# A change to a kernel

A Trainium2 kernel in raw Bass. Each change is traced through the code before it is run; then its result is given, and at the end why.

## The inputs

From the reference program:

~~~python
D_MODEL = 2048
BATCH = 1
SEQ = 128
DEPTH = 2
DEC_BATCH = 1
DEC_SEQ = 128
PAST_LEN = 128
GRID_W = 64
N_MIXERS = 2
N_HEADS = 16
HEAD_DIM = D_MODEL // N_HEADS
NA_ROWS_MAX = 8
NA_COLS = 16
RPB_R = 2 * NA_ROWS_MAX - 1
RPB_C = 2 * NA_COLS - 1
S5_CH = 16
S5_GROUPS = D_MODEL // S5_CH
S5_P = 64
Q_BLOCK = 128
EPS = 1e-6
DT_MIN = 0.001
DT_MAX = 0.1
kernel_name = "hybrid_na_s5_prefix_denoise_step"
_drawn_inputs = setup_inputs
def setup_inputs(seed: int = 0) -> dict:
    key = jax.random.key(seed)
    ks = jax.random.split(key, 32)
    f32 = jnp.float32
    d = D_MODEL
    sd = d ** -0.5
    def nrm(k, shape, s=1.0):
        return jax.random.normal(k, shape, f32) * s
    n_idx = jnp.arange(S5_P, dtype=f32)
    return {
        "x_prompt": nrm(ks[0], (BATCH, SEQ, d)),
        "x_sample": nrm(ks[1], (DEC_BATCH, DEC_SEQ, d)),
        "cache_l0_k": nrm(ks[2], (DEC_BATCH, PAST_LEN, N_HEADS, HEAD_DIM)),
        "cache_l0_v": nrm(ks[3], (DEC_BATCH, PAST_LEN, N_HEADS, HEAD_DIM)),
        "state_l1_s5": nrm(ks[4], (DEC_BATCH, 2, 2, S5_GROUPS, S5_P), 0.5),
        "c": nrm(ks[5], (DEC_BATCH, d)),
        "c_ctx": nrm(ks[6], (d,)),
        "l0_norm_g": 1.0 + nrm(ks[7], (d,), 0.1),
        "l0_w_ada": nrm(ks[8], (d, 3 * d), 0.5 * sd),
        "l0_b_ada": nrm(ks[9], (3 * d,), 0.01),
        "l0_w_in": nrm(ks[10], (d, 4 * d), sd),
        "l0_rpb": nrm(ks[11], (N_HEADS, RPB_R, RPB_C), 0.1),
        "l0_w_out": nrm(ks[12], (d, d), sd),
        "l1_norm_g": 1.0 + nrm(ks[13], (d,), 0.1),
        "l1_w_ada": nrm(ks[14], (d, 3 * d), 0.5 * sd),
        "l1_b_ada": nrm(ks[15], (3 * d,), 0.01),
        "l1_w_in": nrm(ks[16], (d, 2 * d), sd),
        "l1_a_re": -0.5 + nrm(ks[17], (2, S5_GROUPS, S5_P), 0.01),
        "l1_a_im": jnp.pi * n_idx + nrm(ks[18], (2, S5_GROUPS, S5_P), 0.01),
        "l1_log_dt": jax.random.uniform(ks[19], (2, S5_GROUPS), f32,
                                        minval=math.log(DT_MIN), maxval=math.log(DT_MAX)),
        "l1_b_re": nrm(ks[20], (2, S5_GROUPS, S5_P, S5_CH), (2.0 * S5_CH) ** -0.5),
        "l1_b_im": nrm(ks[21], (2, S5_GROUPS, S5_P, S5_CH), (2.0 * S5_CH) ** -0.5),
        "l1_c_re": nrm(ks[22], (2, S5_GROUPS, S5_CH, S5_P), (2.0 * S5_P) ** -0.5),
        "l1_c_im": nrm(ks[23], (2, S5_GROUPS, S5_CH, S5_P), (2.0 * S5_P) ** -0.5),
        "l1_d": nrm(ks[24], (d,)),
        "l1_w_glu": nrm(ks[25], (d, d), sd),
        "l1_b_glu": nrm(ks[26], (d,), 0.01),
        "l1_w_out": nrm(ks[27], (d, d), sd),
        "final_norm_g": 1.0 + nrm(ks[28], (d,), 0.1),
    }
def setup_inputs(seed=0):
    import zlib
    import numpy as np
    out = dict(_drawn_inputs(seed))
    spreads = {}
    factors = {'cache_l0_k': 2.937,
     'l0_b_ada': 4.257,
     'l0_rpb': 64.0,
     'l1_b_ada': 3.047,
     'l1_a_re': 20.615,
     'l1_b_glu': 64.0,
     'l1_c_re': 3.219,
     'l1_c_im': 3.234}
    for name, (base, spread) in spreads.items():
        noise = np.random.default_rng([zlib.crc32(name.encode()), seed]).standard_normal(out[name].shape)
        drawn = base * np.exp(spread * noise) if base else spread * noise
        out[name] = __import__('jax').numpy.asarray(drawn.astype(out[name].dtype))
    for name, factor in factors.items():
        out[name] = (out[name] * factor).astype(out[name].dtype)
    return out
~~~

## The kernel

This version passes the check below. Parts that the changes do not touch are left out, as marked.

~~~python
import math
from contextlib import ExitStack
import concourse.bass as bass
from concourse import mybir
import numpy as np
F32 = mybir.dt.float32
F32R = mybir.dt.float32r
ALU = mybir.AluOpType
ACT = mybir.ActivationFunctionType
AX = mybir.AxisListType.X
P = 128
D = 2048
KT = D // P
NS = 2
BN = 512
CK = 4
NCK = KT // CK
NH = 16
HB = BN // P
EPS = 1e-6
QSCALE = float(P) ** -0.5
GRID_W, NA_COLS, NA_ROWS = 64, 16, 8
NEG = -1e30
S5G, S5P, S5C = 128, 64, 16
CH = 4
NCH = P // CH
M2 = NS * NCH
NW = 4
NR = 16
GW = 2 * NR
NDL = 2 * CH - 1
NQ = 4 * NW
GQ = 2 * NR // 4
B_IN0, B_OUT0, B_IN1, B_GLU, B_OUT1, B_END = 0, 16, 20, 28, 32, 36
A_EARLY = 8
UB = 2 * NCK
NU = B_END * UB
AHEAD = 3
TG = KT // 2
STAGES = (B_IN0, B_OUT0, B_IN1, B_GLU, B_OUT1)
def table_units(n):
    if n < 3:
        return ((3, 8, 6, 10, 10), (11, 15, 15, 19, 20), (17, 21, 20, 27, 28))[n]
    if n < 12:
        steps = ((1, 5, 4, 8, 9), (10, 14, 13, 17, 18), (17, 21, 20, 27, 28))[n % 3]
        return tuple(UB * 4 * (n // 3) + u for u in steps)
    steps = ((2, 6, 5, 9, 10), (8, 12, 11, 15, 16), (16, 20, 19, 22, 23), (22, 27, 25, 29, 30))[n - 12]
    return tuple(UB * B_OUT0 + u for u in steps)
ROUND = 1.5 * 2.0 ** 23
TWO_PI_HI = 6.28125
TWO_PI_LO = 2 * math.pi - TWO_PI_HI
def ada_beside(b):
    if 2 <= b < 14:
        return (12, 8, 9, 10, 13, 11, 14, 15, 16, 17, 18, 19)[b - 2]
    if B_OUT0 <= b < B_OUT0 + 4:
        return 20 + b - B_OUT0
    return None
B_TURNS = B_GLU
ORDER_AT = tuple(UB * (B_IN1 + 1 + w) + 4 for w in range(NW))
U_AT = tuple(x + 2 for x in ORDER_AT)
TICK, TICKS2, PER_UNIT = 1.11, 1.85, 2.8
def scan_plan():
    sums, starts, ends, ticks = [U_AT[0] + 2, U_AT[1] + 2, None, None], [None] * NW, [None] * NW, {}
    done, room = [0] * NW, 0.0
    for k in range(sums[0], UB * B_END):
        room = min(room + PER_UNIT, 2 * PER_UNIT)
        while True:
            due = [w for w in range(NW) if sums[w] is not None and k >= sums[w] + 4 and done[w] < NCH]
            cost = TICKS2 if len(due) == 2 else TICK
            if not due or room < cost:
                break
            room -= cost
            ticks.setdefault(k, []).append([(w, done[w]) for w in due])
            for w in due:
                starts[w] = k if done[w] == 0 else starts[w]
                done[w] += 1
                if done[w] == NCH:
                    ends[w] = k + 1
                    if w + 2 < NW:
                        sums[w + 2] = k + 2
        room = 0.0 if not due else room
    return tuple(sums), tuple(ends), ticks
S_AT, HY_AT, SCAN = scan_plan()
Y_AT = tuple(x + (4, 4, 3, 4)[w] for w, x in enumerate(HY_AT))
X_AT = ((), tuple(UB * B_OUT0 + u for u in (-4, -2, -1, 1, 1, 2, 3, 4)),
        tuple(UB * B_IN1 + u for u in (0, 0, 0, 1, 2, 3, 4, 5)),
        tuple(UB * B_TURNS + u for u in (-5, -4, -2, 2, 10, 11, 17, 18)),
        tuple(UB * B_OUT1 + u for u in (-6, -5, -4, -3, -2, -1, 3, 4)))
X_BANK = ((5, 6, 5, 6, 5, 6, 5, 6), (4, 4, 7, 7, 5, 6, 7, 5), (6, 7, 5, 6, 7, 5, 6, 7), (5, 7, 4, 7, 7, 7, 7, 7),
          (7, 5, 6, 7, 5, 6, 7, 5))
YZ_AT = (230, 231, 236, 241)
BT_FROM = 84
def place(k):
    for first, n in ((B_IN0, 2), (B_TURNS, 3)):
        j = k - UB * first
        if 0 <= j < n * UB:
            return first + j // 2 % n, 2 * (j // (2 * n)) + j % 2
    return k // UB, k % UB
def w_slot(g):
    if g < 6:
        return g % 2, g // 2 + 1
    return (g % 4, g // 4 + 2) if g % 4 < 2 else (g % 4, 8 + (g - 6) // 4 + 1)
def c_slot(n):
    return (n % 2, n // 2 + 1) if n < 8 else (n % 4, n // 4 + (3 if n % 4 < 2 else -1))
def s5_at(starts, n, k):
    return next(((w, k - x) for w, x in enumerate(starts) if 0 <= k - x < n), None)
def quarters_at(starts, k):
    return [(w, q) for w, x in enumerate(starts) for q in range(4) if x + (q // 2 if w == NW - 1 else q) == k]
def outputs_at(k):
    return [(w, k - x) for w, x in enumerate(Y_AT) if 0 <= k - x < 4]
def ahead(k):
    return [(i, g) for i, units in enumerate(X_AT) for g, x in enumerate(units) if x == k]
def tiles_gone(i, g):
    same = [x for x in range(g) if X_BANK[i][x] == X_BANK[i][g]]
    return TG * i + same[-1] + 1 if same else 0
def q_at(hb):
    return (1, 3) if hb else (2, 1)
def k_at(hb):
    return (2, 3) if hb else (2, 2)
def splits_at(k):
    last = UB * (B_END - 1)
    if k < last - 2:
        return (k + 4,)
    return {last - 2: (last + 2, last + 3), last - 1: (last + 4, last + 5), last: (last + 6, last + 7)}.get(k, ())
def acc_bank(b):
    return 4 if b == B_TURNS + 2 else 2 * ((b + (b > B_TURNS + 2)) % 2)
def x_bank(n):
    return X_BANK[n // TG][n % TG]
def is_gate(a):
    return a % 12 >= 8
def fins(b):
    return sum(ada_beside(x) is not None for x in range(b))
def fin_bank(b):
    return 4 if b == B_IN1 else 7
def fin_at(b):
    return 4 if b == B_IN1 else 3 if b % 4 == 3 and b < B_OUT0 else 2
def ada_slot(b):
    return (ada_order(b) - 1) % 2
def ada_order(b):
    return sum(ada_beside(x) is not None for x in range(b))
def build(nc, d):
    with ExitStack() as ctx:
        K = 1024
        def at(name, shape, off, dt=F32):
            return nc.alloc_sbuf_tensor_at(name, shape, dt, offset=16512 + off)
        def sem(name):
            return ctx.enter_context(nc.semaphore(name))
# ... lines 148 to 154 left out
        X = at("X", [P, NS, D], 112 * K)
        gate = at("gate", [P, NS, D], 128 * K)
        WA = at("WA", [P, NS, D], 144 * K)
# ... lines 158 to 197 left out
        btab = at("btab", [P, 4, 4, 2, P], 48 * K)
        ctab = [at(f"ctab{i}", [P, 2, CH, GQ, S5C], x) for i, x in enumerate((64 * K, 68 * K, ar, ar + 4 * K))]
        kd = at("kd", [P, NR, CH * S5C], 72 * K)
        t12 = at("t12", [P, 2, 2, 2, 2 * GW], 76 * K)
        sb = at("sb", [P, 2, NCH, 2, 2 * GW], 112 * K)
        ub = [at(f"ub{i}", [P, NS, BN], (148 + 8 * i) * K) for i in range(2)]
        utf = at("utf", [P, NW, NR, M2], ar)
        hy = [at(f"hy{i}", [P, 2, 8, NCH, NS], x) for i, x in enumerate((ar + 16 * K, ar + 20 * K, ar + 24 * K, m + 8 * K))]
        u2p = at("u2p", [P, 8, 2 * CH * S5C], ar + 24 * K)
        h0 = at("h0", [P, NW, 2, 2 * GW], ar + 28 * K)
        fs = at("fs", [P, 2, S5G], ar + 30 * K)
        fso = at("fso", [P, 2, P], ar + 24 * K)
        u2 = at("u2", [P, CH, 2, P], m + 8 * K)
        ys = at("ys", [P, CH, NR * S5C], m + 12 * K)
        Y = at("Y", [P, NS, D], 48 * K)
        bglu = at("bglu", [P, D], ar)
        gfin = at("gfin", [P, D], ar + 8 * K)
        tg = at("tg", [P, 4, BN], ar + 16 * K)
        ps = ctx.enter_context(nc.psum_tensor("ps", [P, 8, BN], F32))
        band_d = nc.dram_tensor("band_scratch", (NW, 4, 4, 2, S5C, NDL * S5C), F32).ap()
        bt_d = nc.dram_tensor("btab_scratch", (NW, P, NR * 2 * P), F32).ap()
        ct_d = nc.dram_tensor("ctab_scratch", (NW, P, 4, 2 * CH * GQ * S5C), F32).ap()
        u_d = nc.dram_tensor("u_scratch", (NS * P, D), F32).ap()
        x_keep = nc.dram_tensor("x_keep", (P, NS * D), F32).ap()
        gate_d = nc.dram_tensor("gate_rows", (2, NS * D), F32).ap()
        y_d = nc.dram_tensor("y_scratch", (NS * P, D), F32).ap()
# ... lines 224 to 226 left out
        s_araw = [sem(f"araw_in{i}") for i in range(2)]
        s_hi, s_lo, s_wused = sem("w_hi"), sem("w_lo"), sem("w_used")
        s_ada0, s_ada1 = sem("ada_early_used"), sem("ada_used")
        s_cz, s_cond, s_adasb = sem("cond_zero"), sem("cond_ready"), sem("ada_sb")
# ... lines 231 to 244 left out
        s_qT, s_qTsb, s_kT, s_kTsb = sem("qT_pe"), sem("qT_sb"), sem("kT_pe"), sem("kT_sb")
        s_sc, s_sub, s_prob = sem("scores"), sem("scores_shifted"), sem("probs")
        s_pT, s_pTsb, s_pv, s_og = sem("pT_pe"), sem("pT_sb"), sem("pv"), sem("gated_o")
        s_x2in, s_stat, s_rstd = sem("x_again"), sem("square_sums"), sem("rstd")
        s_xn, s_xnv, s_xg, s_finA = sem("x_normed"), sem("x_normed_dve"), sem("x_times_g"), sem("final_act")
        s_ubout = [sem(f"u_stored{i}") for i in range(2)]
        s_u2, s_u2p = sem("u2_in"), sem("u2_ordered")
        s_uT, s_uTsb = sem("uT_pe"), sem("uT_sb")
        s_bt = [sem(f"btab_in{i}") for i in range(4)]
        s_kept, s_back = sem("x_kept"), sem("x_back")
        s_hyf, s_factors = sem("hy_forward"), sem("scan_factors")
        s_ct = [sem(f"ctab_in{i}") for i in range(4)]
        s_kd, s_h0, s_tact = sem("kd_in"), sem("h0_in"), sem("t_affine_act")
        s_S, s_Ssb = sem("S_pe"), sem("S_sb")
        s_scan, s_hy, s_hyb, s_y, s_ysb = sem("scan"), sem("hy"), sem("hy_backward"), sem("y_pe"), sem("y_sb")
        s_yout, s_yin = sem("y_stored"), [sem(f"y_in{i}") for i in range(NW)]
        s_yz, s_last, s_first = sem("y_times_z"), sem("last_streams"), sem("first_stream_out")
        s_fsT, s_fso = sem("fin_T"), sem("fin_sb")
        s_mag = sem("s5_mag")
        s_vec, s_gsig, s_g = sem("vectors_in"), sem("glu_sig"), sem("gated_y")
        s_x2, s_fin, s_out, s_stout = sem("x2"), sem("final"), sem("y_out"), sem("state_out")
        block = ctx.enter_context(nc.Block())
        def entering(w, q):
            xs = slice(16 * q, 16 * q + 16)
            first = h0[:, w, :, xs].rearrange("p i (x s) -> p i x s", s=NS)
            src = sb[:, w % 2, 0:NCH - 1, :, xs].rearrange("p k i (x s) -> p i x k s", s=NS)
            return hy[q], first, src
        def wait_evacuated(eng, b):
            if b < B_OUT0:
                eng.wait_ge(s_evA, NS * (b + 1))
            elif b < B_IN1:
                eng.wait_ge(s_evV, NS * (b - B_OUT0 + 1))
            elif b < B_GLU:
                eng.wait_ge(s_evA, NS * (B_OUT0 + b - B_IN1 + 1))
            else:
                eng.wait_ge(s_evV, NS * (B_IN1 - B_OUT0 + b - B_GLU + 1))
        def whi_at(k):
            first = UB * (B_END - 1)
            return whi_l[:, k - first] if first <= k < first + 4 else whi[:, k % 4]
        def early_bank(c, half):
            return (4, 0)[half] if c == 0 else 4
        def early_slot(e):
            i = e % 4
            return (raw[:, 2 + i], s_raw[2 + i]) if i < 2 else (araw[:, i - 2], s_araw[i - 2])
        def chain(eng, s):
            n = [0]
            def mark(ins):
                n[0] += 1
                ins.then_inc(s, 1)
                eng.wait_ge(s, n[0])
            return mark
        @block.sync
        def _(sp):
            sp.dma_start(condT[:], d["condT"]).then_inc(s_condin, 16)
            def b_table_quarter(n):
                if n == 0:
                    for half in range(2):
                        sp.wait_ge(s_bsout[half], 16 * NQ)
                    sp.wait_ge(s_ctout, 16 * NQ)
                    sp.wait_ge(s_bandout, 128 * NW)
                if n >= 4:
                    sp.wait_ge(s_S, n - 3)
                sp.dma_start(btab[:, n % 4].rearrange("p r i c -> p (r i c)"),
                             bt_d[n // 4, :, n % 4 * 4 * 2 * P:(n % 4 + 1) * 4 * 2 * P]).then_inc(s_bt[n % 4], 16)
            def store_u(w):
                for st in range(NS):
                    sp.wait_ge(s_evA, NS * (B_OUT0 + w) + st + 1)
                    sp.dma_start(u_d[st * P:(st + 1) * P, w * BN:(w + 1) * BN], ub[w % 2][:, st]).then_inc(s_ubout[w % 2], 16)
            def load_u(w):
                sp.wait_ge(s_ubout[w % 2], 32 * (w // 2 + 1))
                if w == 0:
                    sp.wait_ge(s_adaout, fins(B_END))
                else:
                    sp.wait_ge(s_u2p, 2 * w)
                for gh in range(2):
                    for st in range(NS):
                        src = u_d[st * P:(st + 1) * P, w * BN:(w + 1) * BN]
                        sp.dma_start(u2[gh * M2 + st:(gh + 1) * M2:NS],
                                     src.rearrange("(k t) (e g c) -> k t e g c", t=CH, e=2, g=2)[:, :, :, gh]).then_inc(s_u2, 16)
            for g in range(B_END * NCK):
# ... lines 325 to 334 left out
                if 2 <= g < 6:
                    sp.wait_ge(s_wused, 2 * (g - 1))
                elif 6 <= g < 8:
                    sp.wait_ge(s_ada0, A_EARLY * NCK - 3 + g - 6)
                elif g >= 8:
                    sp.wait_ge(s_wused, 2 * (g - 3))
                slot = w_slot(g)[0]
                sp.dma_start(raw[:, slot], d["w"][b, :, c]).then_inc(s_raw[slot], 16)
# ... lines 343 to 364 left out
        def _(pool):
# ... lines 366 to 374 left out
            def b_inputs(n):
                a = apw[:, :, :, n * GQ:(n + 1) * GQ]
                pool.dma_start(par[:, 0:2], d["par"][n, :, 0:2]).then_inc(s_parb, 16)
                pool.wait_ge(s_pow, 1)
                seq(nc.gpsimd.tensor_copy(pw[fwd, 0], a[fwd][:, :, ::-1][:, :, 1:CH + 1]))
                nc.gpsimd.tensor_copy(pw[bwd, 0], a[bwd][:, :, 0:CH]).then_inc(s_pwb, 1)
                pool.wait_ge(s_pwb, n + 1)
            def c_inputs(n):
                a = apw[:, :, :, n * GQ:(n + 1) * GQ]
                pool.dma_start(par[:, 2:4], d["par"][n, :, 2:4]).then_inc(s_parc, 16)
                seq(nc.gpsimd.tensor_copy(pw[fwd, 1], a[fwd][:, :, 1:CH + 1]))
                nc.gpsimd.tensor_copy(pw[bwd, 1], a[bwd][:, :, ::-1][:, :, 0:CH]).then_inc(s_pwc, 1)
                pool.wait_ge(s_pwc, n + 1)
# ... lines 388 to 414 left out
            def store_bands(w):
                pool.wait_ge(s_bandd, 4 * (w + 1))
                for j in range(4):
                    for e in range(2):
                        p0 = 32 * j + 16 * e
                        pool.dma_start(band_d[w, :, j, e].rearrange("q c k -> c q k"),
                                       bands[p0:p0 + 16, :, e].rearrange("p q k c -> p q (k c)")).then_inc(s_bandout, 16)
            def gate_bias(i):
                pool.dma_start(bgate[:], d["bgate"][i].partition_broadcast(NS)).then_inc(s_bg, 16)
            def gate_rows(i, made):
                pool.wait_ge(s_adaout, made)
                for st in range(NS):
                    c0 = st * D + i % 4 * BN
                    pool.dma_start(gate_d[i // 4, c0:c0 + BN], bgate[st:st + 1]).then_inc(s_growout, 16)
                pool.wait_ge(s_growout, 32 * (i + 1))
            def gate_load(lay):
                pool.dma_start(gate[:].rearrange("p s c -> p (s c)"), gate_d[lay].partition_broadcast(P)).then_inc(s_gatein, 16)
            def attention_inputs(hb):
                for name, dst in (("bias", bias_b), ("kcT", kc_b), ("vc", vc_b)):
                    pool.dma_start(dst[:], d[name][hb]).then_inc(s_attin, 16)
# ... lines 435 to 437 left out
            for hb in range(NH // HB):
# ... lines 439 to 442 left out
                if hb == 0:
                    pool.wait_ge(s_wused, 12)
                    attention_inputs(hb)
                if hb == 1:
# ... lines 447 to 490 left out
            def c_table_quarter(n):
                if n >= 2:
                    pool.wait_ge(s_y, n - 1 if n < 10 else max(8, n - 3))
                slot = c_slot(n)[0]
                pool.dma_start(ctab[slot][:].rearrange("p i t g c -> p (i t g c)"), ct_d[n // 4, :, n % 4]).then_inc(s_ct[slot], 16)
            def local_table(w):
                if w >= 1:
                    pool.wait_ge(s_y, 4 * w)
                for e in range(2):
                    for s in range(CH):
                        p0 = e * CH * S5C + s * S5C
                        k0 = (CH - 1 - s) * S5C
                        pool.dma_start(kd[p0:p0 + S5C],
                                       band_d[w, :, :, e].rearrange("q j c k -> c (q j) k")[:, :, k0:k0 + 64]).then_inc(s_kd, 16)
            def load_y(w):
                pool.wait_ge(s_yout, 64 * (w + 1))
                cols = slice(w * BN, (w + 1) * BN)
                pool.dma_start(Y[:, :, cols], y_d[:, cols].rearrange("(s p) c -> p s c", s=NS)).then_inc(s_yin[w], 16)
            def entering_backward(w):
                pool.wait_ge(s_scan, w + 1)
                if w == 0:
                    pool.wait_ge(s_h0, 16)
                for q in range(4):
                    if (w, q) == (0, 2):
                        pool.wait_ge(s_uT, 2 * NW)
                        pool.wait_ge(s_u2p, 2 * NW)
                    if w >= 1:
                        pool.wait_ge(s_y, 4 * w + q - 3)
                    pool.wait_ge(s_wused, HY_AT[w] + q + 1)
                    dst, first, src = entering(w, q)
                    nc.gpsimd.tensor_copy(dst[S5P:P, :, :, NCH - 1], first[S5P:P])
                    nc.gpsimd.tensor_copy(dst[S5P:P, :, :, 0:NCH - 1], src[S5P:P, :, :, ::-1]).then_inc(s_hyb, 1)
# ... lines 523 to 532 left out
                c_table_quarter(n)
            pool.wait_ge(s_S, 4 * NW)
            load_y(0)
            for n in range(8, 12):
                c_table_quarter(n)
            local_table(2)
            load_y(1)
            entering_backward(2)
            for n in range(12, 16):
                c_table_quarter(n)
            local_table(3)
            load_y(2)
            pool.wait_ge(s_hy, 12)
            pool.wait_ge(s_hyb, 12)
            pool.dma_start(X[:].rearrange("p s c -> p (s c)"), x_keep).then_inc(s_back, 16)
            load_y(3)
            pool.wait_ge(s_y, 4 * NW)
            pool.dma_start(bglu[:], d["b_glu"].partition_broadcast(P)).then_inc(s_vec, 16)
            pool.wait_ge(s_hy, 16)
            pool.wait_ge(s_yin[NW - 1], 16)
            gate_load(1)
            pool.dma_start(gfin[:], d["g_fin"].partition_broadcast(P)).then_inc(s_vec, 16)
            pool.wait_ge(s_fso, 1)
            for ri in range(2):
                pool.dma_start(d["new_state"][:, ri].rearrange("d g p -> g d p"),
                               fso[:, ri].rearrange("g (d p) -> g d p", d=2)).then_inc(s_stout, 16)
            pool.wait_ge(s_stout, 32)
            pool.wait_ge(s_kvout, 128)
        @block.tensor
        def _(pe):
            mm = nc.tensor.matmul
            tr = nc.tensor.transpose
            def ada_chunk(bank, rhs, c):
                for j in range(CK):
                    last = mm(ps[32 * j:32 * j + 32, bank], cT32[:, c * CK + j], rhs[:, j * BN:(j + 1) * BN],
                              start=c == 0, stop=c == NCK - 1)
                return last
            def ada_columns(slot, out):
                for i in range(4):
                    last = mm(out[:, 2 * i:2 * i + 2], adasb[:, slot, i * P:(i + 1) * P], sel2[:],
                              start=True, stop=True)
                return last
            pe.wait_ge(s_const, 16 * 4)
            pe.wait_ge(s_cond, 1)
            def ada_early(c, j):
                for i in (j, j + 1):
                    half, part = i // NCK, i % NCK
                    if part == 0 and c >= 1:
                        pe.wait_ge(s_adasb, 2 * c + half if half else 1 if c == 1 else 2 * c)
                    src, landed = early_slot(8 * c + i)
                    pe.wait_ge(landed, 16 * (2 * c + half + 1))
                    ada_chunk(early_bank(c, half), src, part).then_inc(s_ada0, 1)
            def early_columns(c):
                if c >= 1:
                    pe.wait_ge(s_adaEout, c)
                pe.wait_ge(s_adasb, 2 * c + 2)
                for half in range(2):
                    last = ada_columns(half, ps[:, 7, 16 * c + 8 * half:16 * c + 8 * half + 8])
                last.then_inc(s_adaE, 1)
            def early_tiles(c):
                for g in (2 * c, 2 * c + 1):
                    transposed(0, g)
            def tables(k):
                for n in range(NQ):
                    units = table_units(n)
                    for half in range(2):
                        if k == units[1] + half:
# ... lines 600 to 610 left out
                            for r in range(2):
                                for ri in range(2):
                                    c0 = (2 * r + ri) * P
                                    src = bt[:, ri, 4 * half + 2 * r:4 * half + 2 * r + 2].rearrange("p e c -> p (e c)")
                                    last = tr(ps[:, 5 + half, c0:c0 + P], src, ident[:])
# ... lines 616 to 634 left out
            def transposed(i, g):
# ... lines 636 to 645 left out
                if i == 3:
                    pe.wait_ge(s_yin[g // 2], 16)
                    if g == 0:
                        pe.wait_ge(s_uTsb, 2 * NW)
                        pe.wait_ge(s_Ssb, 4 * 4 * NW)
                if i == 4:
                    pe.wait_ge(s_g, 2 * (g // 2 + 1))
                    if g == 0:
                        wait_evacuated(pe, B_TURNS + 2)
                        pe.wait_ge(s_fso, 1)
                if i == 0 and g >= 2:
# ... lines 657 to 668 left out
            def unit(k0, b, u):
                if b in STAGES:
                    pe.wait_ge(s_xlo, TG * STAGES.index(b) + u + 1)
                if u == 0 and b == B_TURNS + 2:
                    pe.wait_ge(s_xlo, TG * STAGES.index(B_TURNS) + AHEAD)
                elif u == 0 and b >= 2:
                    wait_evacuated(pe, b - 3 if b in (B_TURNS + 3, B_TURNS + 4) else b - 2)
                pe.wait_ge(s_lo, k0 + 1)
                if u == UB - 1 and (B_OUT0 <= b < B_IN1 or b >= B_OUT1):
                    products(k0, b, u, (0,)).then_inc(s_first, 1)
                    last = products(k0, b, u, (1,))
                else:
                    last = products(k0, b, u, range(NS))
                last.then_inc(s_wused, 1)
            def products(k0, b, u, streams):
                hi, slot = whi_at(k0), w_slot(k0 // 2)[0]
                for k in range(2):
                    kt = 2 * u + k
                    for st in streams:
                        acc = ps[:, acc_bank(b) + st]
                        mm(acc, xhi[:, kt, st], hi[:, k], start=kt == 0, stop=False)
                        mm(acc, xhi[:, kt, st], wlo[:, slot, k0 % 2, k], start=False, stop=False)
                        last = mm(acc, xlo[:, kt, st], hi[:, k], start=False, stop=kt == KT - 1)
                return last
            def last_block(b):
                wait_evacuated(pe, b - 2)
                for st in range(NS):
                    for u in range(UB):
                        if st == 0:
                            pe.wait_ge(s_lo, UB * b + u + 1)
                        last = products(UB * b + u, b, u, (st,))
                    last.then_inc(s_last, 1)
            def q_or_k(src, dst_bank, s):
                for st in range(NS):
                    for h in range(HB):
                        last = tr(ps[:, dst_bank + st, h * P:(h + 1) * P], src[:, st, h * P:(h + 1) * P], ident[:])
                last.then_inc(s, 1)
# ... lines 706 to 775 left out
            def s5_transposed(w):
                pe.wait_ge(s_u2p, 2 * (w + 1))
                if w == 0:
                    pe.wait_ge(s_adaout, fins(B_END))
                else:
                    pe.wait_ge(s_uTsb, 2 * w)
                for i in range(2):
                    for v in range(4):
                        last = tr(ps[:, 5 + i, v * P:(v + 1) * P], u2p[:, 4 * i + v], ident[:])
                    last.then_inc(s_uT, 1)
# ... lines 786 to 800 left out
            def s5_outputs(w, q):
# ... lines 802 to 807 left out
                if n >= 1:
                    pe.wait_ge(s_ysb, n)
                if n == 0:
                    pe.wait_ge(s_uTsb, 2 * NW)
# ... lines 812 to 823 left out
            def s5_beside(k):
                if k in U_AT:
                    s5_transposed(U_AT.index(k))
                for w, q in outputs_at(k):
                    s5_outputs(w, q)
                if s5_at(S_AT, 4, k):
                    s5_sums(*s5_at(S_AT, 4, k))
                if k == Y_AT[NW - 1] + 4:
                    pe.wait_ge(s_scan, NW)
                    pe.wait_ge(s_ysb, 4 * NW)
                    for ri in range(2):
                        last = tr(ps[:, 6, ri * P:(ri + 1) * P], fs[:, ri], ident[:])
                    last.then_inc(s_fsT, 1)
# ... lines 837 to 861 left out
        def _(act):
# ... lines 863 to 868 left out
            def square_sums(src, c, junk, before, added=None):
                for st in range(NS):
                    if added is not None:
                        act.wait_ge(s_x2, NS * added + st + 1)
                    if before + st > 0:
                        act.wait_ge(s_stat, before + st)
                    af(junk(st), src[:, st, c * BN:(c + 1) * BN], ACT.Square,
                       accum_out=stat[:, 24 + NS * c + st:25 + NS * c + st]).then_inc(s_stat, 1)
            def junk_bank(st):
                return ps[:, 2]
            def junk_wa(st):
                return WA[:, st, 0:BN]
            def root(i):
                act.wait_ge(s_rstd, 2 * i + 1)
                af(stat[:, 8 * i + 4:8 * i + 6], stat[:, 8 * i + 2:8 * i + 4], ACT.Sqrt).then_inc(s_stat, 1)
                act.wait_ge(s_rstd, 2 * i + 2)
            def scale_rows(i, src, dst, blocks):
                for c in blocks:
                    cols = slice(c * BN, (c + 1) * BN)
                    for st in range(NS):
                        last = af(dst[:, st, cols], src[:, st, cols], ACT.Copy, scale=stat[:, 8 * i + 6 + st:8 * i + 7 + st])
                    last.then_inc(s_xn, 1)
# ... lines 891 to 896 left out
            def adasb_early(c, half):
                act.wait_ge(s_ada0, NCK * (2 * c + half + 1))
                if c >= 1:
                    act.wait_ge(s_adaE, c)
                af(adasb[:, half], ps[:, early_bank(c, half)], ACT.Copy).then_inc(s_adasb, 1)
            def tables(k):
                for n in range(NQ):
                    units = table_units(n)
                    for half in range(2):
                        if k == units[1] + half:
# ... lines 907 to 911 left out
                            act.wait_ge(s_bs, 2 * n + half + 1)
                            act.dma_start(bt_d[n // 4, :, c0:c0 + BN], bs[:, half].rearrange("p x c -> p (x c)")).then_inc(s_bsout[half], 16)
                    if k == units[3]:
                        if n >= 4 and n % 4 == 0:
# ... lines 916 to 927 left out
            def split(k):
                g = k // 2
                slot, loads = w_slot(g)
                act.wait_ge(s_raw[slot], 16 * loads)
                last = NU - UB
                if 4 <= k < last:
                    act.wait_ge(s_wused, k - 3)
                if k >= last + 4:
                    act.wait_ge(s_wused, k - 7)
                src = raw[:, slot, (k % 2) * 2 * BN:(k % 2 + 1) * 2 * BN]
                af(whi_at(k).rearrange("p k c -> p (k c)"), src, ACT.Copy).then_inc(s_hi, 1)
# ... lines 939 to 995 left out
            def s5_ordered(w):
                act.wait_ge(s_u2, 64 * (w + 1))
                if w == 0:
                    act.wait_ge(s_factors, 1)
                if w >= 1:
                    act.wait_ge(s_uT, 2 * w)
                for e in range(2):
                    dst = u2p[:].rearrange("p v (e t c) -> p v e t c", e=2, t=CH)[:, :, e]
                    af(dst, u2[:, :, e].rearrange("p t (v c) -> p v t c", c=S5C), ACT.Copy).then_inc(s_u2p, 1)
            def s5_transposed(w, i):
                act.wait_ge(s_uT, 2 * w + i + 1)
                dst = utf[:, w].rearrange("p (g v) m -> p v g m", g=2)[:, 4 * i:4 * i + 4]
                af(dst, ps[:, 5 + i].rearrange("p (v g m) -> p v g m", v=4, g=2), ACT.Copy).then_inc(s_uTsb, 1)
# ... lines 1009 to 1034 left out
                af(fwd[:, :, :, 0], first[0:S5P], ACT.Copy)
                if w == NW - 1:
                    af(bwd[:, :, :, NCH - 1], first[S5P:P], ACT.Copy)
                    nc.scalar.copy(bwd[:, :, :, 0:NCH - 1], src[S5P:P, :, :, ::-1])
                nc.scalar.copy(fwd[:, :, :, 1:NCH], src[0:S5P]).then_inc(s_hy, 1)
            def s5_outputs(w, q):
                n = 4 * w + q
                if w >= 1 and q == 0:
                    act.wait_ge(s_yout, 64 * w)
                act.wait_ge(s_y, n + 1)
                bank = ps[:, 6, 0:4 * M2]
                dst = ys[:, :, 64 * q:64 * q + 64].rearrange("p t (r c) -> p t r c", r=4)
                af(dst, bank.rearrange("p (r t c) -> p t r c", r=4, t=CH), ACT.Gelu_apprx_tanh).then_inc(s_ysb, 1)
                if q == 3:
                    act.wait_ge(s_ysb, n + 1)
                    for e in range(2):
                        c0 = w * BN + e * 256
                        for st in range(NS):
                            act.dma_start(y_d[st * P:(st + 1) * P, c0:c0 + 256].rearrange("(k t) c -> k t c", t=CH),
                                          ys[e * M2 + st:(e + 1) * M2:NS]).then_inc(s_yout, 16)
            def s5_beside(k):
                if k in ORDER_AT:
                    s5_ordered(ORDER_AT.index(k))
                if k in U_AT:
                    for i in range(2):
                        s5_transposed(U_AT.index(k), i)
                for w, q in outputs_at(k):
                    s5_outputs(w, q)
                if s5_at(S_AT, 4, k):
                    s5_sums(*s5_at(S_AT, 4, k))
                for w, q in quarters_at(HY_AT, k):
                    s5_entering(w, q)
                if k == Y_AT[NW - 1] + 4:
                    act.wait_ge(s_fsT, 1)
                    act.wait_ge(s_y, 4 * NW)
                    af(fso[:].rearrange("p i c -> p (i c)"), ps[:, 6, 0:2 * P], ACT.Copy).then_inc(s_fso, 1)
            def early_tiles(c):
                for g in (2 * c, 2 * c + 1):
                    high(0, g)
# ... lines 1074 to 1078 left out
            for k in range(NU):
                b, u = place(k)
                for i, g in ahead(k):
                    if i != 2 or g >= AHEAD:
                        high(i, g)
                if k >= 12 and k != UB * B_IN1 - 1:
                    for x in splits_at(k):
                        split(x)
# ... lines 1087 to 1101 left out
                s5_beside(k)
                if u == UB - 1:
                    if b < B_GLU and not B_OUT0 <= b < B_IN1:
                        act.wait_ge(s_wused, k + 1)
                    if b < B_OUT0:
                        evacuate_in0(b)
# ... lines 1108 to 1116 left out
                    if B_IN1 + NW <= b < B_GLU:
                        c0 = (b - B_IN1 - NW) * BN
                        for st in range(NS):
                            af(WA[:, st, c0:c0 + BN], ps[:, acc_bank(b) + st], ACT.Silu).then_inc(s_evA, 1)
                    if B_OUT0 <= b < B_IN1 or B_OUT1 <= b < B_END - 1:
                        n = b - B_OUT0 if b < B_IN1 else 4 + b - B_OUT1
# ... lines 1123 to 1129 left out
                    if B_GLU <= b < B_OUT1:
                        for st in range(NS):
                            n = NS * (b - B_GLU) + st
                            act.wait_ge(s_evV, NS * (B_IN1 - B_OUT0) + n + 1)
                            if n >= 2:
                                act.wait_ge(s_g, n - 1)
                            af(tg[:, 2 + st], tg[:, st], ACT.Sigmoid).then_inc(s_gsig, 1)
                    if k + 1 == UB * B_IN1:
                        for g in range(AHEAD):
# ... lines 1139 to 1156 left out
        def _(dve):
# ... lines 1158 to 1172 left out
            def mean_squares(i):
                ss_, ms, root, inv = (stat[:, 8 * i + j:8 * i + j + 2] for j in (0, 2, 4, 6))
                dve.wait_ge(s_stat, 9 * i + 8)
                seq(nc.vector.tensor_reduce(ss_, stat[:, 24:32].rearrange("p (c s) -> p s c", s=NS), AX, ALU.add))
                ts(ms, ss_, 1.0 / D, EPS, ALU.mult, ALU.add).then_inc(s_rstd, 1)
                dve.wait_ge(s_stat, 9 * i + 9)
                nc.vector.reciprocal(inv, root).then_inc(s_rstd, 1)
# ... lines 1180 to 1226 left out
            def b_table(n, ri):
                def times(dst, power, v):
                    return tt(dst.rearrange("p (g t c) -> p g t c", t=CH, c=S5C),
                              power.rearrange("p t g -> p g t").unsqueeze(3).to_broadcast([P, GQ, CH, S5C]),
                              v.unsqueeze(2).to_broadcast([P, GQ, CH, S5C]), ALU.mult)
                out = bt[:, ri].rearrange("p g k -> p (g k)")
                times(out, pw[:, 0, 0], bb[:, ri])
                seq(times(m2[:], pw[:, 0, 1], bb[:, 1 - ri]))
                tt(out, out, m2[:], ALU.add if ri else ALU.subtract).then_inc(s_btm, 1)
                dve.wait_ge(s_btm, 2 * n + ri + 1)
# ... lines 1237 to 1243 left out
                def times(dst, power, v):
                    return tt(dst.rearrange("p (t g c) -> p t g c", t=CH, c=S5C),
                              power.unsqueeze(3).to_broadcast([P, CH, GQ, S5C]),
                              v.unsqueeze(1).to_broadcast([P, CH, GQ, S5C]), ALU.mult)
# ... lines 1248 to 1256 left out
            def add_diagonals(n):
                dve.wait_ge(s_bandsb, n + 1)
                dve.wait_ge(s_dm, 16 * (n // 4 + 1))
                diag = bands[:, n % 4, :, CH - 1]
                back = ps[:, 5, P:2 * P].rearrange("p (e k c) -> p e k c", e=2, c=S5C)[:, :, CH - 1]
                seq(tt(diag, diag, back, ALU.add))
                tt(diag, diag, dm[:, n % 4], ALU.add).then_inc(s_bandd, 1)
            def tables(k):
                for n in range(NQ):
                    units = table_units(n)
                    if k == units[0]:
                        b_bar(n)
                    for ri in range(2):
                        if k == units[0] + 1 + ri:
                            b_table(n, ri)
                        if k == units[2] + ri:
                            c_table(n, ri)
                    if k == units[4]:
                        add_diagonals(n)
# ... lines 1276 to 1291 left out
            def split(k):
                g = k // 2
                slot = w_slot(g)[0]
                dve.wait_ge(s_hi, k + 1)
                src = raw[:, slot, (k % 2) * 2 * BN:(k % 2 + 1) * 2 * BN]
                tt(wlo[:, slot, k % 2].rearrange("p k c -> p (k c)"), src,
                   whi_at(k).rearrange("p k c -> p (k c)").bitcast(F32), ALU.subtract).then_inc(s_lo, 1)
            def modulated(i, g):
                n = TG * i + g
                lay = i // 2
                dve.wait_ge(s_tp, n + 1)
                for k in range(2):
                    for st in range(NS):
                        kt = 2 * g + k
                        x = ps[:, x_bank(n), (2 * k + st) * P:(2 * k + st + 1) * P]
                        last = ts(x, x, gsT[:, lay, kt, st:st + 1], shT[:, lay, kt, st:st + 1], ALU.mult, ALU.add)
                last.then_inc(s_taff, 1)
            def low(i, g):
                n = TG * i + g
                dve.wait_ge(s_xhi, n + 1)
                tt(xlo[:, 2 * g:2 * g + 2].rearrange("p k s c -> p (k s c)"), ps[:, x_bank(n)],
                   xhi[:, 2 * g:2 * g + 2].rearrange("p k s c -> p (k s c)").bitcast(F32), ALU.subtract).then_inc(s_xlo, 1)
            def by_head(x):
                return x.rearrange("p (h c) -> p h c", h=HB)
            def over_keys(x):
                return x.unsqueeze(2).to_broadcast([P, HB, P])
# ... lines 1318 to 1363 left out
            def residual(b, lay, buf):
                c0 = b % 4 * BN
                dve.wait_ge(s_gatein, 16 * (lay + 1))
                for st in range(NS):
                    if st == 0:
                        dve.wait_ge(s_first, 4 * lay + b % 4 + 1)
                    else:
                        dve.wait_ge(s_wused, UB * (b + 1))
                    tt(buf[:, st], ps[:, acc_bank(b) + st], gate[:, st, c0:c0 + BN], ALU.mult).then_inc(s_evV, 1)
                    dve.wait_ge(s_evV, NS * (b - B_OUT0 if b < B_IN1 else 8 + b - B_OUT1) + st + 1)
                    tt(X[:, st, c0:c0 + BN], X[:, st, c0:c0 + BN], buf[:, st], ALU.add).then_inc(s_x2, 1)
                dve.wait_ge(s_x2, NS * (b % 4 + 1 + 4 * lay))
            def scan(*steps):
# ... lines 1377 to 1405 left out
            def scanned(w):
                fin = sb[:, w % 2, NCH - 1].rearrange("p i (r e s) -> p i e r s", e=2, s=NS)
                for e in range(2):
                    g0 = w * GW + e * NR
                    last = nc.vector.tensor_copy(fs[:, :, g0:g0 + NR], fin[:, :, e, :, 0])
                last.then_inc(s_scan, 1)
            def s5_beside(k):
                for due in SCAN.get(k, ()):
                    scan(*due)
                    for w, step in due:
                        if step == NCH - 1:
                            scanned(w)
            def early_tiles(c, unit=None):
                dve.wait_ge(s_adaE, c + 1)
                cols = [ps[:, 7, 16 * c + 8 * i:16 * c + 8 * i + 8].rearrange("p (k s) -> p k s", s=NS) for i in range(2)]
                shift_or_scale(cols, 0, c, 4 * c, 4, s_adaEout)
                dve.wait_ge(s_adaEout, c + 1)
                modulated(0, 2 * c)
                if unit is not None:
                    split(unit)
                for g in (2 * c, 2 * c + 1):
                    low(0, g)
# ... lines 1428 to 1430 left out
            for k in range(NU):
                s5_beside(k + 1)
                b, u = place(k)
                for i, g in ahead(k):
# ... lines 1435 to 1438 left out
                    low(i, g)
                if k >= 12 and k != UB * B_IN1 - 1:
                    for x in splits_at(k):
                        split(x)
                modulation(b, u)
                if k in YZ_AT:
                    w = YZ_AT.index(k)
                    if w == 0:
                        wait_evacuated(dve, B_GLU - 1)
                    dve.wait_ge(s_yin[w], 16)
                    cols = slice(w * BN, (w + 1) * BN)
                    tt(WA[:, :, cols], WA[:, :, cols], Y[:, :, cols], ALU.mult).then_inc(s_yz, 1)
# ... lines 1451 to 1458 left out
                if u == UB - 1:
                    if B_OUT0 <= b < B_IN1:
                        if b == B_OUT0:
                            dve.wait_ge(s_x2in, 32)
                        residual(b, 0, pr)
                    if b == B_IN1 - 1:
                        mean_squares(1)
                        dve.wait_ge(s_rstd, 4)
                        for c in (0, 2):
                            cols = slice(c * BN, (c + 1) * BN)
                            for st in range(NS):
                                last = ts(WA[:, st, cols], X[:, st, cols], stat[:, 14 + st:15 + st], None, ALU.mult)
                            last.then_inc(s_xnv, 1)
                    if B_GLU <= b < B_OUT1:
                        c0 = (b - B_GLU) * BN
                        dve.wait_ge(s_wused, k + 1)
                        dve.wait_ge(s_vec, 32)
                        for st in range(NS):
                            n = NS * (b - B_GLU) + st
                            if n >= 2:
                                dve.wait_ge(s_gsig, n - 1)
                            tt(tg[:, st], ps[:, acc_bank(b) + st], bglu[:, c0:c0 + BN], ALU.add).then_inc(s_evV, 1)
                        for st in range(NS):
                            n = NS * (b - B_GLU) + st
                            dve.wait_ge(s_gsig, n + 1)
                            g_ = WA[:, st, c0:c0 + BN]
                            tt(g_, g_, tg[:, 2 + st], ALU.mult).then_inc(s_g, 1)
                    if b == B_OUT1:
                        dve.wait_ge(s_back, 16)
                    if B_OUT1 <= b < B_END - 1:
                        residual(b, 1, tg)
                        cols = slice((b - B_OUT1) * BN, (b - B_OUT1 + 1) * BN)
                        for st in range(NS):
                            last = tt(Y[:, st, cols], X[:, st, cols], gfin[:, cols], ALU.mult)
                        last.then_inc(s_xg, 1)
                    if k + 1 == UB * B_IN1:
                        i = STAGES.index(B_IN1)
                        for g in range(AHEAD):
                            if g % 2 == 0:
                                modulated(i, g)
                            low(i, g)
                        split(k + 4)
            cols = slice((NCK - 1) * BN, NCK * BN)
            for st in range(NS):
                dve.wait_ge(s_last, st + 1)
# ... lines 1504 to 1506 left out
                dve.wait_ge(s_x2, NS * 7 + st + 1)
                tt(Y[:, st, cols], X[:, st, cols], gfin[:, cols], ALU.mult).then_inc(s_xg, 1)
                ss_, ms, root, inv = (stat[:, 16 + j + st:17 + j + st] for j in (0, 2, 4, 6))
                dve.wait_ge(s_stat, 25 + 2 * st)
# ... lines 1511 to 1521 left out
_OUTS = {"y": (NS, P, D), "new_k": (P, D), "new_v": (P, D), "new_state": (2, 2, S5G, S5P)}
def _blocks(w):
    n = w.shape[1] // BN
    v = w.reshape(NCK, CK, P, n, BN).transpose(3, 2, 0, 1, 4)
    return v.reshape(n, P, NCK, CK * BN)
def _quarters(a):
    v = a.reshape(P, NW, 2, 4, 4, -1).transpose(0, 1, 3, 4, 2, 5)
    return v.reshape(a.shape)
def _lay_out(i):
    f = np.float32
    w_in0 = _blocks(i["l0_w_in"]).reshape(4, 4, P, NCK, CK * BN).transpose(1, 0, 2, 3, 4).reshape(16, P, NCK, CK * BN)
    out = {
# ... lines 1534 to 1541 left out
        "b_glu": i["l1_b_glu"],
        "g_fin": i["final_norm_g"],
        "ident": np.eye(P, dtype=f),
        "kcT": i["cache_l0_k"][0].reshape(P, 4, HB, P).transpose(1, 3, 2, 0).reshape(4, P, BN),
# ... lines 1546 to 1560 left out
    c0 = np.clip(q % GRID_W - NA_COLS // 2, 0, GRID_W - NA_COLS)
# ... lines 1562 to 1570 left out
    st = i["state_l1_s5"][0].reshape(2, 2, NW, 2, NR, S5P)
# ... lines 1572 to 1575 left out
def kernel(**inputs):
# ... lines 1577 to 1580 left out
    d = {name: nc.dram_tensor("in_" + name, a.shape, mybir.dt.from_np(a.dtype), kind="ExternalInput").ap()
         for name, a in arrays.items()}
    for name, shape in _OUTS.items():
        d[name] = nc.dram_tensor("out_" + name, shape, F32, kind="ExternalOutput").ap()
# ... lines 1585 to 1590 left out
~~~

## The check

Each version is built for the chip and then run in the instruction-level simulator with its race detector on. The run must end, and the outputs must be finite and agree with the reference within bounds. A version can fail by a data race, a semaphore race, a deadlock, NaN or inf, wrong values, a read of memory that it has not written, or a refusal by the build. The simulator fills memory that was never written with NaN and refuses most reads of bytes that still belong to an earlier tile.

## Change 1, to the kernel above

~~~diff
--- before.py
+++ after.py
@@ -81,7 +81,7 @@
         room = 0.0 if not due else room
     return tuple(sums), tuple(ends), ticks
 S_AT, HY_AT, SCAN = scan_plan()
-Y_AT = tuple(x + (4, 4, 3, 4)[w] for w, x in enumerate(HY_AT))
+Y_AT = tuple(x + (4 if w < 2 else 3) for w, x in enumerate(HY_AT))
 X_AT = ((), tuple(UB * B_OUT0 + u for u in (-4, -2, -1, 1, 1, 2, 3, 4)),
         tuple(UB * B_IN1 + u for u in (0, 0, 0, 1, 2, 3, 4, 5)),
         tuple(UB * B_TURNS + u for u in (-5, -4, -2, 2, 10, 11, 17, 18)),
@@ -257,7 +257,7 @@
         s_kd, s_h0, s_tact = sem("kd_in"), sem("h0_in"), sem("t_affine_act")
         s_S, s_Ssb = sem("S_pe"), sem("S_sb")
         s_scan, s_hy, s_hyb, s_y, s_ysb = sem("scan"), sem("hy"), sem("hy_backward"), sem("y_pe"), sem("y_sb")
-        s_yout, s_yin = sem("y_stored"), [sem(f"y_in{i}") for i in range(NW)]
+        s_yout, s_ylast, s_yin = sem("y_stored"), sem("y_last_half_stored"), [sem(f"y_in{i}") for i in range(NW)]
         s_yz, s_last, s_first = sem("y_times_z"), sem("last_streams"), sem("first_stream_out")
         s_fsT, s_fso = sem("fin_T"), sem("fin_sb")
         s_mag = sem("s5_mag")
@@ -269,6 +269,11 @@
             first = h0[:, w, :, xs].rearrange("p i (x s) -> p i x s", s=NS)
             src = sb[:, w % 2, 0:NCH - 1, :, xs].rearrange("p k i (x s) -> p i x k s", s=NS)
             return hy[q], first, src
+        def store_y(eng, w, e, out):
+            c0 = w * BN + e * 256
+            for st in range(NS):
+                eng.dma_start(y_d[st * P:(st + 1) * P, c0:c0 + 256].rearrange("(k t) c -> k t c", t=CH),
+                              ys[e * M2 + st:(e + 1) * M2:NS]).then_inc(out, 16)
         def wait_evacuated(eng, b):
             if b < B_OUT0:
                 eng.wait_ge(s_evA, NS * (b + 1))
@@ -503,7 +508,9 @@
                         pool.dma_start(kd[p0:p0 + S5C],
                                        band_d[w, :, :, e].rearrange("q j c k -> c (q j) k")[:, :, k0:k0 + 64]).then_inc(s_kd, 16)
             def load_y(w):
-                pool.wait_ge(s_yout, 64 * (w + 1))
+                pool.wait_ge(s_yout, 64 * (w + 1) - (32 if w == NW - 1 else 0))
+                if w == NW - 1:
+                    pool.wait_ge(s_ylast, 32)
                 cols = slice(w * BN, (w + 1) * BN)
                 pool.dma_start(Y[:, :, cols], y_d[:, cols].rearrange("(s p) c -> p s c", s=NS)).then_inc(s_yin[w], 16)
             def entering_backward(w):
@@ -545,11 +552,13 @@
             pool.wait_ge(s_hy, 12)
             pool.wait_ge(s_hyb, 12)
             pool.dma_start(X[:].rearrange("p s c -> p (s c)"), x_keep).then_inc(s_back, 16)
-            load_y(3)
+            pool.wait_ge(s_ysb, 4 * NW)
+            store_y(pool, NW - 1, 1, s_ylast)
             pool.wait_ge(s_y, 4 * NW)
             pool.dma_start(bglu[:], d["b_glu"].partition_broadcast(P)).then_inc(s_vec, 16)
+            load_y(3)
             pool.wait_ge(s_hy, 16)
-            pool.wait_ge(s_yin[NW - 1], 16)
+            pool.wait_ge(s_wused, UB * B_TURNS + 26)
             gate_load(1)
             pool.dma_start(gfin[:], d["g_fin"].partition_broadcast(P)).then_inc(s_vec, 16)
             pool.wait_ge(s_fso, 1)
@@ -1047,11 +1056,9 @@
                 af(dst, bank.rearrange("p (r t c) -> p t r c", r=4, t=CH), ACT.Gelu_apprx_tanh).then_inc(s_ysb, 1)
                 if q == 3:
                     act.wait_ge(s_ysb, n + 1)
-                    for e in range(2):
-                        c0 = w * BN + e * 256
-                        for st in range(NS):
-                            act.dma_start(y_d[st * P:(st + 1) * P, c0:c0 + 256].rearrange("(k t) c -> k t c", t=CH),
-                                          ys[e * M2 + st:(e + 1) * M2:NS]).then_inc(s_yout, 16)
+                    store_y(act, w, 0, s_yout)
+                    if w < NW - 1:
+                        store_y(act, w, 1, s_yout)
             def s5_beside(k):
                 if k in ORDER_AT:
                     s5_ordered(ORDER_AT.index(k))
~~~

### Trace

**Step 1. Hunks in order.**
- `Y_AT`: the offsets become 4, 4, 3, 3, so only w=3 moves. It drives PE and ACT `s5_outputs` (PSUM bank 6) and the `fs` transpose.
- A new semaphore `s_ylast` is added.
- A new helper `store_y` carries the two DMAs of one half `e`, from `ys` to `y_d`.
- `load_y`: w=3 waits `s_yout` 256-32=224 and `s_ylast` 32. Other w are unchanged.
- Pool tail: `load_y(3)` moves behind the new `s_ysb` 16 wait, `store_y(pool, 3, 1, s_ylast)`, the `s_y` 16 wait and the `bglu` load. The wait `s_yin[3]` 16 before `gate_load(1)` becomes `s_wused` UB*B_TURNS+26.
- ACT `s5_outputs`: half 0 is always stored by ACT, half 1 only for w<3.

**Step 2. The schedule numbers.** UB=8, so `ORDER_AT`=172,180,188,196 and `U_AT`=174,182,190,198. `sums` starts as 176,184. The scan of w=0 begins at k=180 with 2 and 3 ticks alternating (20 by k=187), shares from 188, and reaches 32 at k=195, so `HY_AT[0]`=196 and `sums[2]`=197. w=1 reaches 32 at 205, giving 206 and `sums[3]`=207. w=2 ends at 218, giving 219. w=3 ends at 226, giving 227. Old `Y_AT` is 200,210,222,231; new is 200,210,222,230. Outputs of w=3 fall at k=230..233 and the `fs` transpose at 234.

**Step 3. Does w=3 at 230 come before its inputs?** `quarters_at` for w=3 gives k=227,227,228,228 on ACT. ACT reaches `s5_outputs` at 230 after all four. The PE lines that wait on `s_hy` are left out. In printed code order, nothing ACT must do for `hy` comes after a place where it waits for `s_y` 13. The order holds.

**Step 4. Bank 6 at 230..234.** The stage-3 tiles sit at k=219,220,222,226,234,235,241,242 in banks 5,7,4,7,7,7,7,7. None uses bank 6. The `fs` transpose waits `s_ysb` 16, so ACT has finished reading the last output from bank 6. Stage 4 waits `s_fso` 1 at g=0. No conflict comes from the one-unit shift.

**Step 5. The split store.** ACT writes `ys` with `s_ysb` increments; Pool waits `s_ysb` 16 before it reads rows 64..127. ACT waits `s_ysb` n+1=16 for its half. For w=3, `y_d` columns 1536..1791 come from ACT and 1792..2047 from Pool. `s_yout` counts 64 for each of w=0,1,2 and 32 for w=3, which is exactly 224. `s_ylast` counts 2*16=32. `load_y(3)` waits for both full totals, and full totals are what the Trainium skill's DMA page requires for landed data. ACT's own `s_yout` waits are 64, 128 and 192, all reachable. Neither half can be read stale.

**Step 6. Memory under the moved Pool loads.** `sb` takes 2*32*2*64*4 bytes = 32 KiB at 112K, so its odd half lies on `gate` at 128K. `gate_load(1)` still follows `s_hy` 16, after w=3's `sb` reads. `gfin` at ar+8K lies on `utf` (16 KiB at `ar`), whose last readers are covered by `s_y` 16, still waited earlier in the Pool. Removing `s_yin[3]` takes away no protection visible here.

**Step 7. What does the new wait ask for?** UB*B_TURNS+26 = 8*28+26 = 250. Each `unit` gives `s_wused` one increment, so 250 means units k=0..249 are complete. `place` interleaves blocks 28, 29 and 30 over j=0..23: j=18,19 are block 28 u=6,7, j=20,21 block 29, and j=22,23 block 30. Hence block 28 ends at k=243, block 29 at 245, block 30 at 247. Units k=248 and 249 are block 31, u=0 and u=1.

**Step 8. What must happen before PE runs k=248?** In `unit`, b=31 and u=0 takes `wait_evacuated(pe, b - 3 if b in (B_TURNS + 3, B_TURNS + 4) else b - 2)`, so block 28. That is `s_evV` >= 2*(20-16+0+1)=10. The residuals of layer 0 supply 8. The ninth and tenth are `tt(tg[:, st], ps[...], bglu[...], ALU.add).then_inc(s_evV, 1)` at block 28's end, DVE k=243. As a check of the count, layer 1's first residual waits 2*8+0+1=17, which equals 8+8+1, so no hidden source fits.

**Step 9. Can DVE reach those adds?** Just before them stands `dve.wait_ge(s_vec, 32)`. The printed increments of `s_vec` are 16 from `bglu` and 16 from `gfin`. Could an omitted load supply 16, making 32 mean `bglu` alone? `gfin` is read at b=32 in `Y = X * gfin`, and there the printed waits are `s_back`, `s_gatein`, `s_first`, `s_wused` and the chain semaphores. The only printed wait that covers `gfin`'s landing is this `s_vec` 32. So 32 counts both vectors.

**Step 10. Closing the loop.** `gfin` is issued on the Pool after `gate_load(1)`, which now stands behind `s_wused` 250. The chain is:
- Pool waits for PE units 248 and 249.
- PE at 248 waits `s_evV` 10.
- DVE at 243 waits `s_vec` 32 with only 16 from `bglu`.
- The missing 16 is Pool's `gfin` load, which is not yet issued.

PE stops with `s_wused` at no more than 248. Before the change, Pool waited `s_yin[3]`, which needs only the stored `y`, so no such ring existed.

**Step 11. Could something break before it?** PE at k=241 needs `s_yin[3]` for g=6, and `load_y(3)` precedes the new wait. DVE's multiply at 241 needs the same. ACT's sigmoid waits `s_evV` 9 and joins the stall. These places are ordered and run up to 243 without a fault. `s5_entering`, `transposed` and part of `unit`'s callers are left out, and nothing printed depends on them for the ring.

**Step 12. Forecast.** The split stores and the earlier outputs are counted correctly. The ring Pool → PE → DVE → Pool holds on every schedule, because each engine executes its waits in program order. The forecast is a deadlock near unit 248.

Verdict before the run: it deadlocks (chance of passing: 4 in 100).

### Result

The version deadlocked.

~~~text
DeadlockException: Deadlock detected!
simulate(): machine quiescent with 13 timeline(s) still parked — deadlock:
  Core 0: PE waits for DVE, DVE waits for PL, PL waits for PE.
  Core 0: PE is stuck at I-7140 (EventSemaphore, just before kernel.py:698): acc_evacuated_dve (Sem128) is 8 and must be >= 10. DVE I-11777 (TensorTensor, kernel.py:1487) would add 1, but DVE is stuck at it; 15 more instructions would add to it.
  Core 0: DVE is stuck at I-11777 (TensorTensor, kernel.py:1487): vectors_in (Sem215) is 16 and must be >= 32. PL I-1457 (DMACopy, kernel.py:563) would add 16, but comes 1 instruction after I-1456, where PL is stuck.
  Core 0: PL is stuck at I-1456 (DMACopy, kernel.py:436): w_us
~~~

## Trying a fix

Steps 7 to 10 found this ring. `acc_evacuated_dve` 8 of 10 is PE at unit 248; `vectors_in` 16 of 32 is DVE's bias add; PL, cut at `w_us`, is the wait for 250. The `gfin` load must come before that wait.

~~~diff
--- before.py
+++ after.py
@@ -559,7 +559,7 @@
             load_y(3)
             pool.wait_ge(s_hy, 16)
+            pool.dma_start(gfin[:], d["g_fin"].partition_broadcast(P)).then_inc(s_vec, 16)
             pool.wait_ge(s_wused, UB * B_TURNS + 26)
             gate_load(1)
-            pool.dma_start(gfin[:], d["g_fin"].partition_broadcast(P)).then_inc(s_vec, 16)
             pool.wait_ge(s_fso, 1)
             for ri in range(2):
~~~

`s_vec` reaches 32 without unit 248, so DVE adds, PE passes `s_evV` 10 and `s_wused` reaches 250. `gate_load(1)` is first needed at block 32's residual, k=263. `gfin` still follows `s_y` 16 and `s_hy` 16, so `utf` beneath it is free, and no count changes. The remaining risk is a fault of the split store or the earlier `Y_AT` that the deadlock hid, in lines left out. Chance of passing: 91 in 100.

The patched version passed the check.

The run confirms that with the `gfin` load before the wait for 250, the ring is gone and nothing hidden behind it fails in the simulator; the patched version was not run on a chip. The patch cures the fault. It gives up only the hold on `gfin`: that load now runs before unit 248, as the ring requires, while `gate_load(1)` stays behind the wait. `dve.wait_ge(s_vec, 32)` at block 28 still asks for `gfin` before its first use.

## Why change 1 failed

The rule comes from the code and the message: a wait must not need progress that lies behind its own engine's later increment. Before the change, the wait on `s_yin[3]` stood there; it depended on stored `y`, not on unit 248, so the `gfin` load was always reached. The Trainium skill's page on debugging hangs names unsatisfiable semaphore waits as a cause, so a chip would hang too (not run).

The trace in hindsight. The forecast was right. Steps 7 to 10 decided it, and they hold. Recounted, `HY_AT` 196, 206, 219, 227, the `y` store total 224 and the address overlaps also hold. Step 3 leaned on left-out PE lines, and step 9 inferred from printed lines that `s_vec` 32 counts `gfin`; the message confirms the latter by naming the load at I-1457 as the source of the missing 16. The patched version keeps the split store and the earlier `Y_AT`, which settles the doubt of step 3 for the simulator only.

To carry over. When a wait is put before other instructions of its engine, list every semaphore that those later instructions raise and check that the awaited progress needs none of them, above all where one semaphore counts an early and a late load together.
